# A change to a kernel

A Trainium2 kernel in Tile. Each change is traced through the code before it is run; then its result is given, and at the end why.

## The inputs

From the reference program:

~~~python
D_MODEL = 1024
BATCH = 1
SEQ = 512
DEPTH = 1
GRID_W = 64
CTX_LEN = 256
CONV_DIM = D_MODEL
CONV_WIDTH = 31
MLSTM_HEADS = 4
MLSTM_DIM = 2 * D_MODEL
MLSTM_HEAD_DIM = MLSTM_DIM // MLSTM_HEADS
QK_CONV_WIDTH = 5
CHUNK = 128
D_FF = 4 * D_MODEL
N_MOD = 6
EPS = 1e-6
M_INIT = -1e30
IN_SIZES = (CONV_DIM, CONV_DIM, MLSTM_DIM, MLSTM_DIM, MLSTM_DIM, MLSTM_DIM, 4 * MLSTM_HEADS, D_MODEL, D_MODEL)
IN_DIM = sum(IN_SIZES)
IN_SPLITS = tuple(sum(IN_SIZES[:i + 1]) for i in range(len(IN_SIZES) - 1))
kernel_name = 'hybrid_conformer_mlstm_prefix_dit'
_first_inputs = setup_inputs
_narrow_inputs = setup_inputs
~~~

The reference program's inputs, by name, type and shape:

~~~text
x: float32 [1, 512, 1024]
c: float32 [1, 1024]
ctx: float32 [1, 256, 1024]
c_ctx: float32 [1024]
w_mod: float32 [1, 1024, 6144]
b_mod: float32 [1, 6144]
norm1_g: float32 [1, 1024]
w_in: float32 [1, 1024, 12304]
mlstm_gate_b: float32 [1, 16]
qk_conv_w: float32 [1, 5, 4096]
conv_dw_w: float32 [1, 31, 1024]
conv_ln_g: float32 [1, 1024]
conv_ln_b: float32 [1, 1024]
w_conv_out: float32 [1, 1024, 1024]
mlstm_norm_g: float32 [1, 2048]
w_mlstm_out: float32 [1, 2048, 1024]
w_out: float32 [1, 1024, 1024]
norm2_g: float32 [1, 1024]
w_ff1: float32 [1, 1024, 4096]
w_ff2: float32 [1, 4096, 1024]
final_g: float32 [1024]
~~~

## The kernel

This version passes the check below. Parts that the changes do not touch are left out, as marked.

~~~python
from collections import deque
from contextlib import ExitStack
import concourse.bass as bass
from concourse import mybir
from concourse._compat import with_exitstack
from concourse.masks import make_identity
F32 = mybir.dt.float32
F32R = mybir.dt.float32r
AF = mybir.ActivationFunctionType
ALU = mybir.AluOpType
P = 128
D = 1024
KT = D // P
T = 512
C = 256
TOK = C + T
NT = T // P
H = 4
HD = 512
FF = 4096
NFF = FF // P
NS = 6
NX = 3
NE = 3
NWM = 4
LOWP = 800
EPS = 1e-6
NEG = -1e30
KS = HD ** -0.5
O_BM = 0
O_G1 = O_BM + 48
O_G2 = O_G1 + KT
O_LG = O_G2 + KT
O_LB = O_LG + KT
O_MG = O_LB + KT
O_GB = O_MG + 16
O_QK = O_GB + 1
O_DW = O_QK + 32 * 5
NCOL = O_DW + KT * 31
@with_exitstack
def block(ctx, tc, a, out):
    nc = tc.nc
    mm = nc.tensor.matmul
    cst = ctx.enter_context(tc.tile_pool(name="cst", bufs=1))
    wp = ctx.enter_context(tc.tile_pool(name="wp", bufs=4))
    hp = ctx.enter_context(tc.tile_pool(name="hp", bufs=8))
    dr = ctx.enter_context(tc.tile_pool(name="dr", bufs=1, space=bass.MemoryType.DRAM))
    col = cst.tile([P, NCOL], F32, name="col")
    ident = cst.tile([P, P], F32, name="ident")
    make_identity(nc, ident)
    ones = cst.tile([P, P], F32, name="ones")
    nc.gpsimd.memset(ones, 1.0)
    nhalf = cst.tile([P, 8], F32, name="nhalf")
    nc.gpsimd.memset(nhalf, -0.5)
    epsc = cst.tile([P, 1], F32, name="epsc")
    nc.gpsimd.memset(epsc, EPS)
    modc = cst.tile([P, 6, KT], F32, name="modc")
    affc = cst.tile([P, KT], F32, name="affc")
    zm = cst.tile([P, 8, 64], F32, name="zm")
    lns = [cst.tile([P, T], F32, name=f"lns{i}") for i in range(2)]
    def ccol(o, n=1):
        return col[:, o:o + n]
    def rstd_(dst, ms, n):
        nc.gpsimd.tensor_scalar(out=dst, in0=ms, scalar1=1.0, scalar2=EPS, op0=ALU.mult, op1=ALU.add)
        nc.gpsimd.tensor_tensor(out=dst, in0=dst, in1=nhalf[:, :n], op=ALU.pow)
    def rstd2(sq):
        nc.gpsimd.tensor_scalar(out=sq[:, 2:3], in0=sq[:, 0:1], scalar1=sq[:, 1:2], scalar2=EPS, op0=ALU.add, op1=ALU.add)
        nc.gpsimd.tensor_tensor(out=sq[:, 3:4], in0=sq[:, 2:3], in1=nhalf[:, :1], op=ALU.pow)
    def wraw(nm="wraw"):
        return wp.tile([P, D], F32, tag="wraw", name=nm, bufs=3)
    wlast = [None]
    mlast = [None]
    def wpiece(src, shape, scale=None, pin=lambda e, f: f()):
        k, n = shape
        raw = wraw()
        hi = wp.tile([P, D], F32R, tag="whi", name="whi")
        lo = wp.tile([P, D], F32R, tag="wlo", name="wlo")
        s = slice(0, k * n)
        nc.sync.dma_start(out=raw[:, s], in_=src)
        if scale is not None:
            nc.vector.tensor_tensor(out=raw, in0=raw, in1=scale, op=ALU.mult)
        pin("act", lambda: nc.scalar.copy(out=hi[:, s], in_=raw[:, s]))
        wlast[0] = pin("dve", lambda: nc.vector.tensor_tensor(out=lo[:, s], in0=raw[:, s], in1=hi[:, s].bitcast(F32),
                                                              op=ALU.subtract))
        return (hi[:, s].rearrange("p (k n) -> p k n", k=k), lo[:, s].rearrange("p (k n) -> p k n", k=k))
    def mm3(dst, l, r, start, stop):
        mm(dst, lhsT=l[0], rhs=r[0], start=start, stop=False)
        mm(dst, lhsT=l[0], rhs=r[1], start=False, stop=False)
        mlast[0] = mm(dst, lhsT=l[1], rhs=r[0], start=False, stop=stop)
    def split(hi, lo, src):
        nc.scalar.copy(out=hi, in_=src)
        return nc.vector.tensor_tensor(out=lo, in0=src, in1=hi.bitcast(F32), op=ALU.subtract)
    hT = [hp.tile([P, 2, TOK], F32R, tag="h", name=f"hT{k}") for k in range(KT)]
    def hsl(k, lo_, n):
        return hT[k][:, 0, lo_:lo_ + n], hT[k][:, 1, lo_:lo_ + n]
    def projT(dst, w, base, width):
        o = 0
        while o < width:
            n = min(512, width - o)
            for k in range(KT):
                mm3(dst[:, o:o + n], (w[0][:, k, :], w[1][:, k, :]), hsl(k, base + o, n), k == 0, k == KT - 1)
            o += n
    def projN(dsts, w, kp, base):
        for t, dst in enumerate(dsts):
            for kk in range(2):
                k = 2 * kp + kk
                mm3(dst, hsl(k, base + t * P, P), (w[0][:, kk, :], w[1][:, kk, :]), k == 0, k == KT - 1)
    cdr = dr.tile([KT, P, T], F32, name="cdr")
    hd = dr.tile([16, P, T], F32, name="hd")
    Hd = dr.tile([64, TOK], F32, name="Hd")
    sd = dr.tile([NS + NX + NE, P, T], F32, name="sd")
    queue = deque()
    def pump(n):
        while n > 0 and queue:
            queue.popleft()()
            n -= 1
    with ExitStack() as hs:
        hq2 = hs.enter_context(tc.tile_pool(name="hq2", bufs=2))
        hqa = hs.enter_context(tc.tile_pool(name="hqa", bufs=1))
        hq = hs.enter_context(tc.tile_pool(name="hq", bufs=1))
        p0s = ExitStack()
        p0 = p0s.enter_context(tc.tile_pool(name="p0", bufs=1))
        p0b = p0s.enter_context(tc.tile_pool(name="p0b", bufs=2))
        ps = ctx.enter_context(tc.tile_pool(name="ps", bufs=4, space=bass.MemoryType.PSUM))
        def bank(nm):
            return ps.tile([P, 512], F32, tag="b", name=nm, bufs=4)
        def bank_a(nm):
            return ps.tile([P, 512], F32, tag="a", name=nm, bufs=4)
        def crow(src, nm):
            r_ = p0.tile([P, D], F32, name=nm)
            nc.sync.dma_start(out=r_[0:1, :], in_=src)
            for n in range(2):
                nn = slice(n * 512, (n + 1) * 512)
                pc = bank("pcr")
                mm(pc, lhsT=ones[0:1, :], rhs=r_[0:1, nn], start=True, stop=True)
                slu = nc.scalar.activation(out=r_[:, nn], in_=pc, func=AF.Silu)
            return r_, slu
        pins = {}
        def pin(e, f):
            if e in pins:
                with tc.issue_after(pins[e].ins):
                    pins[e] = f()
            else:
                pins[e] = f()
            return pins[e]
        cL, pins["act"] = crow(a["c"][0:1, :], "cL")
        ssq = p0.tile([P, 6], F32, name="ssq")
        rs = p0.tile([P, 6], F32, name="rs")
        def xload(t):
            xt = p0.tile([P, D], F32, name=f"xt{t}")
            src = a["ctx"][t * P:(t + 1) * P, :] if t < 2 else a["x"][(t - 2) * P:(t - 1) * P, :]
            nc.sync.dma_start(out=xt, in_=src)
            return xt
        def xstat(t, xt, dve=False):
            junk = p0.tile([P, D], F32, tag=f"jnk{int(dve)}", name="junk")
            acc = ssq[:, t:t + 1]
            if dve:
                pin("dve", lambda: nc.vector.scalar_tensor_tensor(out=junk, in0=xt, scalar=1.0 / D, in1=xt, op0=ALU.mult,
                                                                  op1=ALU.mult, accum_out=acc))
            else:
                pin("act", lambda: nc.scalar.activation(out=junk, in_=xt, func=AF.Square, scale=1.0 / 32.0, accum_out=acc))
            rstd_(rs[:, t:t + 1], ssq[:, t:t + 1], 1)
        def xscale(t, xt, n):
            return nc.vector.tensor_scalar(out=xt[:, :n], in0=xt[:, :n], scalar1=rs[:, t:t + 1], scalar2=None,
                                           op0=ALU.mult)
        m1 = p0.tile([P, 2, KT, 2], F32, name="m1")
        def modload(j, parts=(1, 0)):
            r = {}
            for s in parts:
                raw = p0.tile([P, D], F32, tag="wm", name="wm", bufs=NWM)
                nc.sync.dma_start(out=raw, in_=a["wmt"][s, j])
                r[s] = raw
            return r
        def moddot1(j, c, cv, raw, s):
            return nc.vector.scalar_tensor_tensor(out=raw, in0=raw, scalar=1.0, in1=cv, op0=ALU.mult, op1=ALU.mult,
                                                  accum_out=m1[:, c, j, s:s + 1])
        def moddot(j, c, cv, raws=None):
            raws = raws or modload(j)
            for s in (1, 0):
                moddot1(j, c, cv, raws[s], s)
            modaff(j, c)
        def modaff(j, c):
            for s in (1, 0):
                nc.vector.tensor_scalar(out=m1[:, c, j, s:s + 1], in0=m1[:, c, j, s:s + 1],
                                        scalar1=ccol(O_BM + s * KT + j), scalar2=None, op0=ALU.add)
            return nc.vector.tensor_scalar(out=m1[:, c, j, 1:2], in0=m1[:, c, j, 1:2], scalar1=1.0,
                                           scalar2=ccol(O_G1 + j), op0=ALU.add, op1=ALU.mult)
        def hmake(j, c, pt, tl, o, p=lambda e, f: f()):
            n = len(tl) * P
            for i, xt in enumerate(tl):
                p("pe", lambda: nc.tensor.transpose(pt[:, i * P:(i + 1) * P], xt[:, j * P:(j + 1) * P], ident))
            hf = p0b.tile([P, T], F32, tag="hf", name="hf")
            hi, lo = hT[j][:, 0, o:o + n], hT[j][:, 1, o:o + n]
            p("act", lambda: nc.scalar.activation(out=hf[:, :n], in_=pt[:, :n], func=AF.Identity,
                                                  scale=m1[:, c, j, 1:2], bias=m1[:, c, j, 0:1]))
            p("act", lambda: nc.scalar.copy(out=hi, in_=hf[:, :n]))
            p("dve", lambda: nc.vector.tensor_tensor(out=lo, in0=hf[:, :n], in1=hi.bitcast(F32), op=ALU.subtract))
        xl = [xload(t + 2) for t in range(NT)]
        nc.sync.dma_start(out=col, in_=a["col"])
        raw0 = modload(0)
        for t in range(NT):
            xstat(t + 2, xl[t], t % 2 == 1)
        for t in range(NT - 1):
            pin("dve", lambda: xscale(t + 2, xl[t], 3 * P))
        pin("dve", lambda: moddot1(0, 0, cL, raw0[1], 1))
        pin("dve", lambda: xscale(NT + 1, xl[NT - 1], 3 * P))
        pin("dve", lambda: moddot1(0, 0, cL, raw0[0], 0))
        pin("dve", lambda: modaff(0, 0))
        sacc = [(bank_a if i < 4 else bank)("sacc") for i in range(NS)]
        off = lambda e, f: f()
        def products(j, w, rng):
            for i in rng:
                mm3(sacc[i], (w[0][:, i, :], w[1][:, i, :]), hsl(j, C, T), j == 0, j == KT - 1)
            pins["pe"] = mlast[0]
        def xrest(t):
            x_ = xl[t][:, 3 * P:]
            pin("act", lambda: nc.scalar.activation(out=x_, in_=x_, func=AF.Copy, scale=rs[:, t + 2:t + 3]))
        wn = wpiece(a["was"][0], (NS, P), pin=pin)
        hmake(0, 0, bank("pt"), xl, C, pin)
        for j in range(KT):
            w = wn
            if j < KT - 1:
                wn = wpiece(a["was"][j + 1], (NS, P), pin=off if j else pin)
                moddot(j + 1, 0, cL)
            if j == 0:
# ... lines 226 to 228 left out
            if j < KT - 1:
                hmake(j + 1, 0, bank("pt"), xl, C, (lambda e, f: pin(e, f) if e == "pe" else f()) if j else pin)
            if j == 0:
                xrest(2)
                xrest(3)
            products(j, w, range(NS // 2, NS))
        xc = [xload(t) for t in range(2)]
        for t in range(2):
            junk = p0.tile([P, D], F32, tag="jnk0", name="junk")
            nc.scalar.activation(out=junk, in_=xc[t], func=AF.Square, scale=1.0 / 32.0, accum_out=ssq[:, t:t + 1])
            rstd_(rs[:, t:t + 1], ssq[:, t:t + 1], 1)
            xscale(t, xc[t], D)
        cC, _ = crow(a["cc"][0:1, :], "cC")
        for i in range(NS):
            so = p0b.tile([P, T], F32, tag="hf", name="so")
            nc.scalar.activation(out=so, in_=sacc[i], func=AF.Sigmoid)
            nc.sync.dma_start(out=sd[i], in_=so)
        side = deque()
        def tick():
            if side:
                side.popleft()()
        def ctxpart(j):
            moddot(j, 1, cC)
            hmake(j, 1, bank("ptc"), xc, 0)
        for j in range(KT):
            side.append(lambda j=j: ctxpart(j))
        pools = {}
        def gates():
            with tc.tile_pool(name="p1", bufs=1) as p1:
                w = wpiece(a["wg"], (KT, P))
                Gc, Gl = bank_a("Gc"), bank_a("Gl")
                projT(Gc, w, 0, C)
                projT(Gl, w, C, T)
                msk = p1.tile([64, TOK], F32, name="msk")
                nc.sync.dma_start(out=msk, in_=a["msk"])
                one64 = p1.tile([64, TOK], F32, name="one64")
                nc.gpsimd.memset(one64, 1.0)
                Gs = p1.tile([P, TOK], F32, name="Gs")
                for r in range(4):
                    R = slice(32 * r, 32 * r + 32)
                    st = slice(None, None, -1) if r % 2 else slice(None)
                    gb = col[R, O_GB:O_GB + 1]
                    nc.scalar.activation(out=Gs[R, 0:C][:, st], in_=Gc[R, 0:C], func=AF.Identity, bias=gb)
                    nc.scalar.activation(out=Gs[R, C:TOK][:, st], in_=Gl[R, :], func=AF.Identity, bias=gb)
                zi = p1.tile([64, TOK], F32, name="zi")
                nc.scalar.copy(out=zi, in_=Gs[64:128, :])
                zf = Gs[0:64, :]
                L = p1.tile([64, TOK], F32, name="L")
                nc.vector.scalar_tensor_tensor(out=L, in0=zf, scalar=-1.0, in1=zf, op0=ALU.mult, op1=ALU.min)
                nc.scalar.activation(out=L, in_=L, func=AF.Exp)
                nc.scalar.activation(out=L, in_=L, func=AF.Ln, bias=ones[0:64, 0:1])
                nc.vector.scalar_tensor_tensor(out=L, in0=zf, scalar=0.0, in1=L, op0=ALU.min, op1=ALU.subtract)
                LM = p1.tile([64, TOK], F32, name="LM")
                nc.vector.tensor_tensor(out=LM, in0=L, in1=msk, op=ALU.mult)
                Fr = p1.tile([64, TOK], F32, name="Fr")
                Qp = p1.tile([64, TOK + 2], F32, name="Qp")
                Mx = p1.tile([64, TOK], F32, name="Mx")
                nc.gpsimd.memset(Qp, 0.0)
                nc.vector.tensor_tensor_scan(out=Mx, data0=L, data1=zi, initial=NEG, op0=ALU.add, op1=ALU.max)
                nc.vector.tensor_tensor_scan(out=Fr, data0=one64, data1=LM, initial=0.0, op0=ALU.mult, op1=ALU.add)
                nc.vector.tensor_tensor(out=LM, in0=L, in1=LM, op=ALU.subtract)
                nc.vector.tensor_tensor_scan(out=Qp[:, 1:TOK + 1][:, ::-1], data0=one64, data1=LM[:, ::-1],
                                             initial=0.0, op0=ALU.mult, op1=ALU.add)
                nc.vector.tensor_tensor(out=zi, in0=zi, in1=Fr, op=ALU.subtract)
                Hs = p1.tile([64, TOK], F32, name="Hs")
                Z = p1.tile([64, 2, T], F32, name="Z")
# ... lines 295 to 299 left out
                def finish():
                    pz = bank("pz")
                    for i in range(8):
                        nc.tensor.transpose(pz[:, i * 64:(i + 1) * 64], Z[:, i // 4, (i % 4) * P:(i % 4 + 1) * P],
                                            ident[0:64, 0:64])
                    nc.scalar.copy(out=zm.rearrange("p a b -> p (a b)"), in_=pz)
                return finish, p1
        def qk_tile(h, i, which, hi, lo):
            f = (16 if which == "k" else 0) + 4 * h + i
            w = wpiece(a["wqk"][f], (KT, P))
            raw = hq2.tile([P, 774], F32, tag="craw", name="craw")
            acc = hq2.tile([P, 770], F32, tag="cacc", name="cacc")
# ... lines 312 to 337 left out
        def glu_steps(j):
            up = hq2.tile([P, 8, 94], F32, tag="up", name="up")
            u = up[:, :, 15:79]
            def step(s):
                w = wpiece(a["wglu"][s, j], (KT, P))
                pg = bank("pg")
                projT(pg, w, C, T)
                pv = pg.rearrange("p (r c) -> p r c", r=8)
                if s:
                    nc.gpsimd.memset(up[:, :, 0:15], 0.0)
                    nc.gpsimd.memset(up[:, :, 79:94], 0.0)
                    nc.scalar.activation(out=u, in_=pv, func=AF.Sigmoid)
                else:
                    nc.vector.tensor_tensor(out=u, in0=pv, in1=u, op=ALU.mult)
                    conv31(j, up)
                tick()
            return [lambda: step(1), lambda: step(0)]
        def glu_tile(j):
            for st in glu_steps(j):
                st()
        def conv31(j, up):
            acc = hqa.tile([P, T], F32, tag="ca", name="ca", bufs=2)
            accv = acc.rearrange("p (r c) -> p r c", r=8)
            def tap(d):
                w_ = ccol(O_DW + 31 * j + d)
                if d == 0:
                    nc.scalar.activation(out=accv, in_=up[:, :, 0:64], func=AF.Copy, scale=w_)
                else:
                    nc.vector.scalar_tensor_tensor(out=accv, in0=up[:, :, d:d + 64], scalar=w_, in1=accv,
                                                   op0=ALU.mult, op1=ALU.add)
# ... lines 368 to 371 left out
        ln = {"m0": hqa.tile([P, T], F32, name="lnm0"), "s1": lns[0], "s2": lns[1]}
        def lnstat(j, acc, sq):
            if j == 0:
                pm0 = bank("pm0")
# ... lines 376 to 386 left out
        def lnfinish():
            mu, rv = ln["s1"], ln["s2"]
            p1_, p2_ = bank("ps1"), bank("ps2")
            mm(p1_, lhsT=ones, rhs=ln["s1"], start=True, stop=True)
            mm(p2_, lhsT=ones, rhs=ln["s2"], start=True, stop=True)
            nc.scalar.activation(out=mu, in_=p1_, func=AF.Copy, scale=1.0 / D)
            sq = hq2.tile([P, T], F32, tag="cacc", name="sq")
            nc.scalar.activation(out=sq, in_=mu, func=AF.Square)
            nc.vector.scalar_tensor_tensor(out=rv, in0=p2_, scalar=1.0 / D, in1=sq, op0=ALU.mult, op1=ALU.subtract)
            nc.vector.tensor_scalar(out=rv, in0=rv, scalar1=0.0, scalar2=None, op0=ALU.max)
            nc.scalar.activation(out=rv, in_=rv, func=AF.Sqrt, bias=epsc)
            nc.vector.reciprocal(out=rv, in_=rv)
        def ab_early(i):
            w = wpiece(a["wab"][i - NS], (KT, P))
            pg = bank("pab")
            projT(pg, w, C, T)
            so = hq2.tile([P, T], F32, tag="cacc", name="so")
            nc.scalar.activation(out=so, in_=pg, func=AF.Sigmoid)
            nc.sync.dma_start(out=sd[i], in_=so)
            tick()
        def k_proj(h):
            khi = pools["kv"].tile([P, 4, TOK], F32R, tag="kvh", name="khi")
            klo = pools["kv"].tile([P, 4, TOK], F32R, tag="kvl", name="klo")
            for i in range(4):
                qk_tile(h, i, "k", khi, klo)
            return khi, klo
        def q_proj(h):
            qhi = hq.tile([P, 4, T], F32R, tag="qh", name="qhi")
            qlo = hq.tile([P, 4, T], F32R, tag="ql", name="qlo")
            for i in range(4):
                qk_tile(h, i, "q", qhi, qlo)
            return qhi, qlo
        def p5_steps(h):
            sg = hq.tile([P, NT, HD], F32, tag="sg", name="sg")
            acc = []
            def step(kp):
                if kp == 0:
                    acc.extend(bank("p5") for _ in range(NT))
                projN(acc, wpiece(a["wp5"][h, kp], (2, HD)), kp, C)
                if kp == 3:
                    for t in range(NT):
                        nc.scalar.copy(out=sg[:, t, :], in_=acc[t])
            return sg, deque([lambda kp=kp: step(kp) for kp in range(4)])
        def attend(h, he, he2, khi, klo, qhi, qlo, more, mid):
            sg, p5 = p5_steps(h)
            def scores(t):
                sp = bank_a("spc"), bank_a("spl")
                tt = slice(t * P, (t + 1) * P)
                for x_, (o, n) in enumerate(((0, C), (C, T))):
                    for i in range(4):
                        mm3(sp[x_][:, :n], (qhi[:, i, tt], qlo[:, i, tt]),
                            (khi[:, i, o:o + n], klo[:, i, o:o + n]), i == 0, i == 3)
                return sp
# ... lines 440 to 443 left out
            for t in range(NT):
# ... lines 445 to 454 left out
                den = he2.tile([P, 4], F32, tag="den", name="den")
                E = []
                for d in range(2):
                    r = 32 * d + 4 * t + h
                    e = pools["E"].tile([P, TOK], F32, tag=f"E{d}", name=f"E{d}")
                    if d == 0:
                        nc.sync.dma_start(out=e[:, :dg + P], in_=Hd[r:r + 1, :dg + P].to_broadcast([P, dg + P]))
                    else:
                        nc.sync.dma_start(out=e[:, :C], in_=Hd[r:r + 1, T:TOK].to_broadcast([P, C]))
                        nc.sync.dma_start(out=e[:, dg:], in_=Hd[r:r + 1, t * P:T].to_broadcast([P, TOK - dg]))
                    sgn = 1 - 2 * d
                    nc.gpsimd.affine_select(out=e[:, dg:dg + P], in_=e[:, dg:dg + P], pattern=[[-sgn, P]],
                                            compare_op=ALU.is_ge, fill=NEG, base=0, channel_multiplier=sgn)
                    for o, n in ((0, dg + P),) if d == 0 else rng[1]:
                        nc.scalar.activation(out=e[:, o:o + n], in_=e[:, o:o + n], func=AF.Exp, bias=zm[:, t, r:r + 1])
                    for n_, (o, n) in enumerate(rng[d]):
                        nc.vector.scalar_tensor_tensor(out=e[:, o:o + n], in0=sp[n_][:, o - C * n_:o - C * n_ + n], scalar=KS,
                                                       in1=e[:, o:o + n], op0=ALU.mult, op1=ALU.mult,
                                                       accum_out=den[:, 2 * d + n_:2 * d + n_ + 1])
                    E.append(e)
                nc.vector.tensor_tensor(out=den[:, 0:3:2], in0=den[:, 0:3:2], in1=den[:, 1:4:2], op=ALU.add)
                dn = he2.tile([P, 2], F32, tag="dn", name="dn")
                nc.vector.scalar_tensor_tensor(out=dn, in0=den[:, 0:3:2], scalar=-1.0, in1=den[:, 0:3:2],
                                               op0=ALU.mult, op1=ALU.max)
                r = 4 * t + h
                nc.vector.tensor_tensor(out=dn, in0=dn, in1=zm[:, 4 + t, r:r + 33:32], op=ALU.max)
                nc.vector.reciprocal(out=dn, in_=dn)
                pm_ = he.tile([P, TOK], F32, tag="pm_", name="pm_")
                nc.vector.tensor_scalar(out=pm_[:, :dg + P], in0=E[0][:, :dg + P], scalar1=dn[:, 0:1],
                                        scalar2=None, op0=ALU.mult)
                for o, n in ((0, C), (dg, P)):
                    nc.vector.scalar_tensor_tensor(out=pm_[:, o:o + n], in0=E[1][:, o:o + n], scalar=dn[:, 1:2],
                                                   in1=pm_[:, o:o + n], op0=ALU.mult, op1=ALU.add)
                if t < NT - 1:
                    nc.vector.tensor_scalar(out=pm_[:, dg + P:], in0=E[1][:, dg + P:], scalar1=dn[:, 1:2],
                                            scalar2=None, op0=ALU.mult)
                if t < 2:
                    pth = he.tile([P, 6, P], F32R, tag=f"pth{t}", name="pth")
                    ptl = he.tile([P, 6, P], F32R, tag=f"ptl{t}", name="ptl")
                else:
                    if t == 2:
                        pth2 = hq.tile([P, 2, 6, P], F32R, tag="qh", name="pth2")
                        ptl2 = hq.tile([P, 2, 6, P], F32R, tag="ql", name="ptl2")
                    pth, ptl = pth2[:, t - 2], ptl2[:, t - 2]
                for hf in range(2):
                    tp = bank("tp")
                    for j in range(3):
                        jj = 3 * hf + j
                        nc.tensor.transpose(tp[:, j * P:(j + 1) * P], pm_[:, jj * P:(jj + 1) * P], ident)
                    js = slice(3 * hf, 3 * hf + 3)
                    split(pth[:, js, :], ptl[:, js, :], tp[:, :384].rearrange("p (j t) -> p j t", j=3))
                Ps.append((pth, ptl))
            pump(9)
            nc.scalar.activation(out=sg, in_=sg, func=AF.Sigmoid)
            vhi = pools["kv"].tile([P, 6, HD], F32R, tag="kvh", name="vhi")
            vlo = pools["kv"].tile([P, 6, HD], F32R, tag="kvl", name="vlo")
            pv = [(bank_a if j < 2 else bank)("pv") for j in range(6)]
            for kp in range(4):
                projN(pv, wpiece(a["wv"][h, kp], (2, HD)), kp, 0)
            for j in range(6):
                split(vhi[:, j, :], vlo[:, j, :], pv[j])
            def store(t, hm):
                st = he.tile([P, HD], F32, tag="st", name="st")
                nc.vector.transpose(out=st, in_=hm)
                for i in range(4):
                    nc.sync.dma_start(
                        out=hd[4 * h:4 * h + 4, :, t * P + 32 * i:t * P + 32 * i + 32].rearrange(
                            "k (b r) c -> r (k b) c", r=32),
                        in_=st[32 * i:32 * i + 32, :].rearrange("r (b c) -> r b c", c=32))
            for t in range(NT):
                po = bank("po")
                for j in range(6):
                    mm3(po, (Ps[t][0][:, j, :], Ps[t][1][:, j, :]), (vhi[:, j, :], vlo[:, j, :]), j == 0, j == 5)
                hm = he2.tile([P, HD], F32, tag="hm", name="hm")
                sq = he2.tile([P, 2], F32, tag="sq", name="sq")
                nc.scalar.activation(out=hm, in_=po, func=AF.Square, scale=HD ** -0.5, accum_out=sq[:, 0:1])
                rstd_(sq[:, 1:2], sq[:, 0:1], 1)
                nc.vector.scalar_tensor_tensor(out=hm, in0=po, scalar=sq[:, 1:2], in1=sg[:, t, :],
                                               op0=ALU.mult, op1=ALU.mult)
                store(t, hm)
                if mid and t == 1:
                    mid()
            pump(9)
        glu_tile(0)
        for i in range(NS, NS + NX):
            ab_early(i)
        qh = q_proj(0)
        while side:
            tick()
        p0s.close()
        pools["kv"] = hs.enter_context(tc.tile_pool(name="kvp", bufs=1))
        fin, _ = gates()
        kh = k_proj(0)
        fin()
        he = hs.enter_context(tc.tile_pool(name="he", bufs=1))
        he2 = hs.enter_context(tc.tile_pool(name="he2", bufs=2))
        pools["E"] = hs.enter_context(tc.tile_pool(name="heE", bufs=2))
        def lnend():
            pump(9)
            lnfinish()
        for h in range(H):
            if h:
                kh = k_proj(h)
                if h == H - 1:
                    glu_tile(7)
                qh = q_proj(h)
            if h < H - 1:
                attend(h, he, he2, *kh, *qh, lambda: glu_steps(2 * h + 1), None)
            else:
                attend(h, he, he2, *kh, *qh,
                              lambda: [lambda i=i: ab_early(i) for i in range(NS + NX, NS + NX + NE)], lnend)
            if h < H - 1:
                glu_tile(2 * h + 2)
    with ExitStack() as fs:
        ma = fs.enter_context(tc.tile_pool(name="ma", bufs=1))
        mp = fs.enter_context(tc.tile_pool(name="mp", bufs=16))
        m1p = fs.enter_context(tc.tile_pool(name="m1p", bufs=1))
        m2p = fs.enter_context(tc.tile_pool(name="m2p", bufs=3))
        m3p = fs.enter_context(tc.tile_pool(name="m3p", bufs=1))
        def big(shape, dt, nm):
            return ma.tile(shape, dt, tag="big", name=nm)
        def m4(shape, dt, nm):
            return mp.tile(shape, dt, tag="m", name=nm, bufs=8)
        def s2(nm, dt=F32):
            return mp.tile([P, T], dt, tag="s", name=nm, bufs=16)
        def h6(shape, dt, nm):
            return hp.tile(shape, dt, tag="h", name=nm)
        def t2(nm, n=T):
            return m2p.tile([P, n], F32, tag="t2", name=nm)
        cvb = big([P, KT, T], F32, "cv")
        cv = [cvb[:, j, :] for j in range(KT)]
        for j in range(KT):
            nc.sync.dma_start(out=cv[j], in_=cdr[j])
        cB = m3p.tile([P, D], F32, tag="r1", name="cB")
        nc.sync.dma_start(out=cB, in_=a["c"][0:1, :].to_broadcast([P, D]))
        nc.scalar.activation(out=cB, in_=cB, func=AF.Silu)
        mods = deque((ch, j) for ch in (2, 3, 4, 5) for j in range(KT))
        mraw = deque()
        def modfetch():
            if mods:
                ch, j = mods.popleft()
                raw = wp.tile([P, D], F32, tag="wm", name="wmt", bufs=2)
                nc.gpsimd.dma_start(out=raw, in_=a["wmt"][ch, j])
                mraw.append((ch, j, raw))
        def mod(after=None):
            if not mraw:
                return
            ch, j, raw = mraw.popleft()
            with tc.issue_after((after or wlast[0]).ins):
                nc.vector.scalar_tensor_tensor(out=raw, in0=raw, scalar=1.0, in1=cB, op0=ALU.mult, op1=ALU.mult,
                                               accum_out=modc[:, ch, j:j + 1])
            if j == KT - 1:
                nc.vector.tensor_tensor(out=modc[:, ch, :], in0=modc[:, ch, :], in1=ccol(O_BM + ch * KT, KT),
                                        op=ALU.add)
            modfetch()
        modfetch()
        modfetch()
        for j in range(KT):
            nc.vector.tensor_tensor(out=cv[j], in0=cv[j], in1=lns[0], op=ALU.subtract)
            nc.vector.tensor_tensor(out=cv[j], in0=cv[j], in1=lns[1], op=ALU.mult)
            lsilu = nc.scalar.activation(out=cv[j], in_=cv[j], func=AF.Silu, scale=ccol(O_LG + j), bias=ccol(O_LB + j))
        sig = [s2(f"sig{i}") for i in range(16)]
        for i in range(NS + NX + NE):
            nc.sync.dma_start(out=sig[i], in_=sd[i])
        def ab_tile(i):
            w = wpiece(a["wab"][i - NS], (KT, P))
            pg = bank("pab")
            projT(pg, w, C, T)
            with tc.issue_after(lsilu.ins):
                nc.scalar.activation(out=sig[i], in_=pg, func=AF.Sigmoid)
        for i in range(NS + NX + NE, 16):
            ab_tile(i)
            mod()
        act = []
        for j in range(KT):
            aj = m4([P, 2, T], F32R, "act")
            split(aj[:, 0, :], aj[:, 1, :], cv[j])
            act.append(aj)
        hm_ = []
        def hmload(k):
            if k == 0:
                hb = big([P, KT, 2, T], F32R, "hmT")
                hm_.extend(hb[:, i, :, :] for i in range(KT))
            if k >= KT:
                hm_.append(h6([P, 2, T], F32R, "hmT"))
            raw = t2("hraw")
            nc.sync.dma_start(out=raw, in_=hd[k])
            nc.scalar.activation(out=hm_[k][:, 0, :], in_=raw, func=AF.Copy, scale=ccol(O_MG + k))
            nc.vector.scalar_tensor_tensor(out=hm_[k][:, 1, :], in0=raw, scalar=ccol(O_MG + k),
                                           in1=hm_[k][:, 0, :].bitcast(F32), op0=ALU.mult, op1=ALU.subtract)
        for k in range(16):
            queue.append(lambda k=k: hmload(k))
        def row(src, r_, after=None):
            pr = bank("pr")
            with tc.issue_after((after or mlast[0]).ins):
                nc.tensor.transpose(pr[0:KT, 0:P], src, ident)
            t_ = t2("rowt", P)
            nc.scalar.copy(out=t_[0:KT, :], in_=pr[0:KT, 0:P])
            rd = dr.tile([KT, P], F32, name="rowd")
            nc.sync.dma_start(out=rd, in_=t_[0:KT, :])
            nc.sync.dma_start(out=r_, in_=rd.rearrange("j p -> (j p)")[None, :].to_broadcast([P, D]))
            return r_
        for j in range(KT):
# ... lines 658 to 662 left out
            pump(2)
            mod()
        ga1 = row(modc[:, 2, :], m1p.tile([P, D], F32, tag="r2", name="ga1"))
        yT = []
        ws = []
        for j in range(KT):
            pc = bank("pym")
            for s in range(2):
# ... lines 671 to 674 left out
                if s == 0:
                    mod()
            if j == KT - 1:
                ws = [wpiece(a["wo"][k], (1, D), ga1) for k in range(2)]
            y_ = sig[KT + j]
            nc.vector.tensor_tensor(out=y_, in0=pc, in1=y_, op=ALU.mult)
            nc.vector.tensor_tensor(out=y_, in0=y_, in1=sig[j], op=ALU.add)
            yt = m4([P, 2, T], F32R, "yT")
            split(yt[:, 0, :], yt[:, 1, :], y_)
            yT.append(yt)
            mod()
            if j == 6:
                nc.vector.tensor_scalar(out=affc, in0=modc[:, 4, :], scalar1=1.0, scalar2=None, op0=ALU.add)
                nc.vector.tensor_tensor(out=affc, in0=affc, in1=ccol(O_G2, KT), op=ALU.mult)
        x1 = []
        for t in range(NT):
            x_ = h6([P, D], F32, "x1")
            nc.sync.dma_start(out=x_, in_=a["x"][t * P:(t + 1) * P, :])
            x1.append(x_)
        aff2 = row(affc, h6([P, D], F32, "aff2"))
        sh2 = row(modc[:, 3, :], h6([P, D], F32, "sh2"))
        po = [(bank_a if i < 4 else bank)("pwo") for i in range(8)]
        NP1 = 5
        for k in range(KT):
            if k >= 2:
                ws.append(wpiece(a["wo"][k], (1, D), ga1))
            w = ws[k]
            if k < NP1:
                for t in range(NT):
                    tt = slice(t * P, (t + 1) * P)
                    for n in range(2):
                        nn = slice(n * 512, (n + 1) * 512)
                        mm3(po[2 * t + n], (yT[k][:, 0, tt], yT[k][:, 1, tt]), (w[0][:, 0, nn], w[1][:, 0, nn]),
                            k == 0, False)
        def w1first(i):
            raw = wraw()
            nc.sync.dma_start(out=raw, in_=a["w1"][i])
            hl = [[], []]
            for n in range(2):
                nn = slice(n * 512, (n + 1) * 512)
                hi, lo = s2("w1h", F32R), s2("w1l", F32R)
                split(hi, lo, raw[:, nn])
                for p_, x_ in ((0, hi), (1, lo)):
                    hl[p_] += [x_[:, k * P:(k + 1) * P] for k in range(4)]
            return hl
        w1 = [w1first(i) for i in range(4)]
        h2T = big([P, 2, KT, T], F32R, "h2T")
        sqs = [m2p.tile([P, 4], F32, name=f"ss{t}", bufs=1) for t in range(NT)]
        xhs = {}
        tlast = [None]
        def last_part(t):
            tt = slice(t * P, (t + 1) * P)
            for n in range(2):
                nn = slice(n * 512, (n + 1) * 512)
                for k in range(NP1, KT):
                    w = ws[k]
                    mm3(po[2 * t + n], (yT[k][:, 0, tt], yT[k][:, 1, tt]), (w[0][:, 0, nn], w[1][:, 0, nn]),
                        False, k == KT - 1)
                nc.vector.tensor_tensor(out=x1[t][:, nn], in0=po[2 * t + n], in1=x1[t][:, nn], op=ALU.add)
                nc.scalar.activation(out=po[2 * t + n], in_=x1[t][:, nn], func=AF.Square, scale=1.0 / 32.0,
                                     accum_out=sqs[t][:, n:n + 1])
            rstd2(sqs[t])
            return mlast[0]
        def scaled(t, hf):
            hh = slice(hf * 512, (hf + 1) * 512)
            xh = xhs[t, hf] = t2("xh")
            nc.vector.scalar_tensor_tensor(out=xh, in0=x1[t][:, hh], scalar=sqs[t][:, 3:4], in1=aff2[:, hh],
                                           op0=ALU.mult, op1=ALU.mult)
            nc.vector.tensor_tensor(out=xh, in0=xh, in1=sh2[:, hh], op=ALU.add)
        def turned(t, after):
            tt = slice(t * P, (t + 1) * P)
            for hf in range(2):
                pt = bank_a("pt2")
                with tc.issue_after(after.ins):
                    for k in range(4):
                        nc.tensor.transpose(pt[:, k * P:(k + 1) * P], xhs[t, hf][:, k * P:(k + 1) * P], ident)
                ptv = pt.rearrange("p (k t) -> p k t", k=4)
                kk = slice(4 * hf, 4 * hf + 4)
                tlast[0] = split(h2T[:, 0, kk, tt], h2T[:, 1, kk, tt], ptv)
        last_part(0)
        scaled(0, 0)
        scaled(0, 1)
        last_part(1)
        scaled(1, 0)
        turned(0, last_part(2))
        scaled(1, 1)
        l3 = last_part(3)
        scaled(2, 0)
        turned(1, l3)
        def rest(after):
            scaled(2, 1)
            scaled(3, 0)
            turned(2, after)
            scaled(3, 1)
            turned(3, after)
        NG = 8
        fg = m3p.tile([P, D], F32, tag="r1", name="fg")
        nc.sync.dma_start(out=fg, in_=a["fg"][0:1, :].to_broadcast([P, D]))
        def w1load(g):
            r = []
            for i in range(4):
                w = wpiece(a["w1"][4 * g + i], (KT, P))
                r.append([[w[p_][:, k, :] for k in range(KT)] for p_ in range(2)])
                mod(tlast[0])
            return r
        def ff1(g, ws):
            r = []
            pfs = []
            if g == 0:
                pfs = [bank("pf") for _ in range(4)]
            for o, n in ((0, 256), (256, 256)) if g == 0 else ():
                if o:
                    rest(mlast[0])
                for i in range(4):
                    for k in range(KT):
                        mm3(pfs[i][:, o:o + n], (ws[i][0][k], ws[i][1][k]),
                            (h2T[:, 0, k, o:o + n], h2T[:, 1, k, o:o + n]), k == 0, k == KT - 1)
            for i in range(4):
                w = ws[i]
                if g == 0:
                    pf = pfs[i]
                else:
                    pf = bank("pf")
                    for k in range(KT):
                        mm3(pf, (w[0][k], w[1][k]), (h2T[:, 0, k, :], h2T[:, 1, k, :]), k == 0, k == KT - 1)
                rl = t2("rl")
                nc.scalar.activation(out=rl, in_=pf, func=AF.Relu)
                nc.scalar.activation(out=rl, in_=rl, func=AF.Square)
                ft = h6([P, 2, T], F32R, "fT") if g % 2 == 0 else m4([P, 2, T], F32R, "fT")
                split(ft[:, 0, :], ft[:, 1, :], rl)
                r.append(ft)
            return r
        def w2load(g):
            r = []
            for i in range(4):
                raw = wraw("w2raw")
                nc.sync.dma_start(out=raw, in_=a["w2"][4 * g + i])
                nc.vector.tensor_tensor(out=raw, in0=raw, in1=ga2, op=ALU.mult)
                hi = m4([P, D], F32R, "w2h")
                nc.scalar.copy(out=hi, in_=raw)
                lo = []
                for n in range(2):
                    nn = slice(n * 512, (n + 1) * 512)
                    l_ = s2("w2l", F32R)
                    nc.vector.tensor_tensor(out=l_, in0=raw[:, nn], in1=hi[:, nn].bitcast(F32), op=ALU.subtract)
                    lo.append(l_)
                r.append((hi, lo))
            return r
        def ff2(g, ft, w2):
            for t in range(NT):
                tt = slice(t * P, (t + 1) * P)
                if g == NG - 1:
                    sq = m2p.tile([P, 4], F32, tag="ss", name="ss")
                for n in range(2):
                    nn = slice(n * 512, (n + 1) * 512)
                    pf = bank("pf2")
                    for i in range(4):
                        mm3(pf, (ft[i][:, 0, tt], ft[i][:, 1, tt]), (w2[i][0][:, nn], w2[i][1][n]), i == 0, i == 3)
                    nc.vector.tensor_tensor(out=x1[t][:, nn], in0=pf, in1=x1[t][:, nn], op=ALU.add)
                    if g == NG - 1:
                        xh = t2("xh")
                        nc.scalar.activation(out=xh, in_=x1[t][:, nn], func=AF.Square, scale=1.0 / 32.0,
                                             accum_out=sq[:, n:n + 1])
                        nc.vector.tensor_tensor(out=x1[t][:, nn], in0=x1[t][:, nn], in1=fg[:, nn], op=ALU.mult)
                if g == NG - 1:
                    rstd2(sq)
                    for n in range(2):
                        nn = slice(n * 512, (n + 1) * 512)
                        if n:
                            nc.vector.tensor_scalar(out=x1[t][:, nn], in0=x1[t][:, nn], scalar1=sq[:, 3:4],
                                                    scalar2=None, op0=ALU.mult)
                        else:
                            nc.scalar.activation(out=x1[t][:, nn], in_=x1[t][:, nn], func=AF.Copy, scale=sq[:, 3:4])
                        nc.sync.dma_start(out=out[t * P:(t + 1) * P, nn], in_=x1[t][:, nn])
        prev = None
        for g in range(NG):
            ft = ff1(g, w1)
            m_ = mlast[0]
            if g + 1 < NG:
                w1 = w1load(g + 1)
            if g == 0:
                ga2 = row(modc[:, 5, :], m1p.tile([P, D], F32, tag="r2", name="ga2"), m_)
            if prev is not None:
                ff2(*prev)
            w2 = w2load(g)
            prev = (g, ft, w2)
        ff2(*prev)
def _layout(np, i):
    x = np.ascontiguousarray
    f = {k: np.asarray(v) for k, v in i.items()}
    w_in = f["w_in"][0]
    d = {"x": x(f["x"][0]), "ctx": x(f["ctx"][0]), "c": x(f["c"]), "fg": x(f["final_g"][None, :])}
    def cols(v, n=P):
        return v.reshape(-1, n).T
    def tiles(w, n):
        k, m = w.shape
        return x(w.reshape(k // P, P, m // n, n).transpose(2, 1, 0, 3))
    gcol = np.zeros(P, np.int64)
    for r in range(P):
        kind = 1 if r < 64 else 0
        dirn = (r // 32) % 2
        gcol[r] = dirn * 8 + kind * 4 + r % 4
# ... lines 877 to 879 left out
    d["col"] = x(np.concatenate([
        cols(f["b_mod"][0]), cols(f["norm1_g"][0]), cols(f["norm2_g"][0]), cols(f["conv_ln_g"][0]),
        cols(f["conv_ln_b"][0]), cols(f["mlstm_norm_g"][0]), gb[gcol][:, None], qw, dw], axis=1))
    wm = f["w_mod"][0]
    d["wmt"] = x(wm.T.reshape(6, KT, P, D))
    d["cc"] = x(f["c_ctx"][None, :])
    d["wg"] = x(tiles(w_in[:, 10240:10256][:, gcol], P)[0].reshape(P, -1))
    d["wglu"] = tiles(w_in[:, 0:2048], P).reshape(2, KT, P, -1)
    d["wqk"] = tiles(w_in[:, 2048:6144], P).reshape(32, P, -1)
    def nat(w):
        return x(w.reshape(4, 2, P, H, HD).transpose(3, 0, 2, 1, 4).reshape(H, 4, P, -1))
    d["wv"] = nat(w_in[:, 6144:8192])
    d["wp5"] = nat(w_in[:, 8192:10240])
# ... lines 893 to 910 left out
def build(shapes):
    import concourse.bacc as bacc
    import concourse.tile as tile
    nc = bacc.Bacc("TRN2", target_bir_lowering=False, num_devices=1, dynamic_dma_scratch_size=4096)
    aps = {k: nc.dram_tensor(f"in_{k}", s, F32, kind="ExternalInput").ap() for k, s in shapes.items()}
    out = nc.dram_tensor("out_0_dram", (T, D), F32, kind="ExternalOutput").ap()
    with tile.TileContext(nc) as tc:
        block(tc, aps, out)
    return nc
def kernel(**inputs):
    import numpy as np
    from concourse.bass_utils import run_bass_kernel_spmd
    d = _layout(np, inputs)
    nc = build({k: v.shape for k, v in d.items()})
    r = run_bass_kernel_spmd(nc, [{f"in_{k}": v for k, v in d.items()}], core_ids=[0])
    return np.asarray(r.results[0]["out_0_dram"]).reshape(1, T, D)
~~~

## The check

Each version is built for the chip and then run in the instruction-level simulator with its race detector on. The run must end, and the outputs must be finite and agree with the reference within bounds. A version can fail by a data race, a semaphore race, a deadlock, NaN or inf, wrong values, a read of memory that it has not written, or a refusal by the build. The simulator fills memory that was never written with NaN and refuses most reads of bytes that still belong to an earlier tile. Tile gives a tile its slot at its first write; tiles of one tag take their slots in the order in which the code first writes them, while other ready work may be reordered; a deadlock over slots is found when the kernel is built.

## Change 1, to the kernel above

~~~diff
--- before.py
+++ after.py
@@ -20,8 +20,8 @@
 FF = 4096
 NFF = FF // P
 NS = 6
-NX = 3
-NE = 3
+NX = 5
+NE = 2
 NWM = 4
 LOWP = 800
 EPS = 1e-6
@@ -238,7 +238,9 @@
             nc.scalar.activation(out=junk, in_=xc[t], func=AF.Square, scale=1.0 / 32.0, accum_out=ssq[:, t:t + 1])
             rstd_(rs[:, t:t + 1], ssq[:, t:t + 1], 1)
             xscale(t, xc[t], D)
-        cC, _ = crow(a["cc"][0:1, :], "cC")
+        cC = p0.tile([P, D], F32, name="cC")
+        nc.sync.dma_start(out=cC, in_=a["cc"][0:1, :].to_broadcast([P, D]))
+        nc.scalar.activation(out=cC, in_=cC, func=AF.Silu)
         for i in range(NS):
             so = p0b.tile([P, T], F32, tag="hf", name="so")
             nc.scalar.activation(out=so, in_=sacc[i], func=AF.Sigmoid)
@@ -514,13 +516,22 @@
             for j in range(6):
                 split(vhi[:, j, :], vlo[:, j, :], pv[j])
             def store(t, hm):
-                st = he.tile([P, HD], F32, tag="st", name="st")
+                st = he2.tile([P, HD], F32, tag="st", name="st")
+                if h == H - 1:
+                    th = bank_a("th")
+                    for i in range(4):
+                        nc.tensor.transpose(th[:, i * P:(i + 1) * P], hm[:, i * P:(i + 1) * P], ident)
+                    nc.scalar.copy(out=st, in_=th)
+                    nc.sync.dma_start(out=hd[4 * h:4 * h + 4, :, t * P:(t + 1) * P].rearrange("i p t -> p i t"),
+                                      in_=st.rearrange("p (i t) -> p i t", i=4))
+                    return
                 nc.vector.transpose(out=st, in_=hm)
                 for i in range(4):
                     nc.sync.dma_start(
                         out=hd[4 * h:4 * h + 4, :, t * P + 32 * i:t * P + 32 * i + 32].rearrange(
                             "k (b r) c -> r (k b) c", r=32),
                         in_=st[32 * i:32 * i + 32, :].rearrange("r (b c) -> r b c", c=32))
+            pend = None
             for t in range(NT):
                 po = bank("po")
                 for j in range(6):
@@ -531,11 +542,16 @@
                 rstd_(sq[:, 1:2], sq[:, 0:1], 1)
                 nc.vector.scalar_tensor_tensor(out=hm, in0=po, scalar=sq[:, 1:2], in1=sg[:, t, :],
                                                op0=ALU.mult, op1=ALU.mult)
-                store(t, hm)
+                if h < H - 1:
+                    store(t, hm)
+                elif pend:
+                    store(*pend)
+                pend = (t, hm)
                 if mid and t == 1:
                     mid()
             pump(9)
-        glu_tile(0)
+            if h == H - 1:
+                store(*pend)
         for i in range(NS, NS + NX):
             ab_early(i)
         qh = q_proj(0)
@@ -552,19 +568,20 @@
         def lnend():
             pump(9)
             lnfinish()
+        glus = iter(range(KT))
         for h in range(H):
             if h:
                 kh = k_proj(h)
-                if h == H - 1:
-                    glu_tile(7)
+                if h == 1 or h == H - 1:
+                    glu_tile(next(glus))
                 qh = q_proj(h)
             if h < H - 1:
-                attend(h, he, he2, *kh, *qh, lambda: glu_steps(2 * h + 1), None)
+                attend(h, he, he2, *kh, *qh, lambda: glu_steps(next(glus)), None)
             else:
                 attend(h, he, he2, *kh, *qh,
                               lambda: [lambda i=i: ab_early(i) for i in range(NS + NX, NS + NX + NE)], lnend)
             if h < H - 1:
-                glu_tile(2 * h + 2)
+                glu_tile(next(glus))
     with ExitStack() as fs:
         ma = fs.enter_context(tc.tile_pool(name="ma", bufs=1))
         mp = fs.enter_context(tc.tile_pool(name="mp", bufs=16))
@@ -694,7 +711,7 @@
         aff2 = row(affc, h6([P, D], F32, "aff2"))
         sh2 = row(modc[:, 3, :], h6([P, D], F32, "sh2"))
         po = [(bank_a if i < 4 else bank)("pwo") for i in range(8)]
-        NP1 = 5
+        NP1 = 4
         for k in range(KT):
             if k >= 2:
                 ws.append(wpiece(a["wo"][k], (1, D), ga1))
@@ -722,7 +739,7 @@
         sqs = [m2p.tile([P, 4], F32, name=f"ss{t}", bufs=1) for t in range(NT)]
         xhs = {}
         tlast = [None]
-        def last_part(t):
+        def last_part(t, between=None):
             tt = slice(t * P, (t + 1) * P)
             for n in range(2):
                 nn = slice(n * 512, (n + 1) * 512)
@@ -733,6 +750,8 @@
                 nc.vector.tensor_tensor(out=x1[t][:, nn], in0=po[2 * t + n], in1=x1[t][:, nn], op=ALU.add)
                 nc.scalar.activation(out=po[2 * t + n], in_=x1[t][:, nn], func=AF.Square, scale=1.0 / 32.0,
                                      accum_out=sqs[t][:, n:n + 1])
+                if n == 0 and between:
+                    between()
             rstd2(sqs[t])
             return mlast[0]
         def scaled(t, hf):
@@ -758,15 +777,16 @@
         scaled(1, 0)
         turned(0, last_part(2))
         scaled(1, 1)
-        l3 = last_part(3)
+        last_part(3, lambda: turned(1, mlast[0]))
         scaled(2, 0)
-        turned(1, l3)
-        def rest(after):
-            scaled(2, 1)
-            scaled(3, 0)
-            turned(2, after)
-            scaled(3, 1)
-            turned(3, after)
+        scaled(2, 1)
+        def rest(i):
+            if i == 1:
+                scaled(3, 0)
+                turned(2, mlast[0])
+            elif i == 2:
+                scaled(3, 1)
+                turned(3, mlast[0])
         NG = 8
         fg = m3p.tile([P, D], F32, tag="r1", name="fg")
         nc.sync.dma_start(out=fg, in_=a["fg"][0:1, :].to_broadcast([P, D]))
@@ -783,12 +803,12 @@
             if g == 0:
                 pfs = [bank("pf") for _ in range(4)]
             for o, n in ((0, 256), (256, 256)) if g == 0 else ():
-                if o:
-                    rest(mlast[0])
                 for i in range(4):
                     for k in range(KT):
                         mm3(pfs[i][:, o:o + n], (ws[i][0][k], ws[i][1][k]),
                             (h2T[:, 0, k, o:o + n], h2T[:, 1, k, o:o + n]), k == 0, k == KT - 1)
+                    if not o:
+                        rest(i)
             for i in range(4):
                 w = ws[i]
                 if g == 0:
@@ -832,20 +852,25 @@
                         mm3(pf, (ft[i][:, 0, tt], ft[i][:, 1, tt]), (w2[i][0][:, nn], w2[i][1][n]), i == 0, i == 3)
                     nc.vector.tensor_tensor(out=x1[t][:, nn], in0=pf, in1=x1[t][:, nn], op=ALU.add)
                     if g == NG - 1:
-                        xh = t2("xh")
-                        nc.scalar.activation(out=xh, in_=x1[t][:, nn], func=AF.Square, scale=1.0 / 32.0,
+                        if n == 0:
+                            xo = h6([P, D], F32, "xo")
+                        nc.vector.tensor_tensor(out=xo[:, nn], in0=x1[t][:, nn], in1=fg[:, nn], op=ALU.mult)
+                        nc.scalar.activation(out=pf, in_=x1[t][:, nn], func=AF.Square, scale=1.0 / 32.0,
                                              accum_out=sq[:, n:n + 1])
-                        nc.vector.tensor_tensor(out=x1[t][:, nn], in0=x1[t][:, nn], in1=fg[:, nn], op=ALU.mult)
+                        if n == 0:
+                            nc.vector.tensor_scalar(out=sq[:, 2:3], in0=sq[:, 0:1], scalar1=EPS, scalar2=None,
+                                                    op0=ALU.add)
                 if g == NG - 1:
-                    rstd2(sq)
+                    nc.scalar.activation(out=sq[:, 3:4], in_=sq[:, 1:2], func=AF.Sqrt, bias=sq[:, 2:3])
+                    nc.vector.reciprocal(out=sq[:, 3:4], in_=sq[:, 3:4])
                     for n in range(2):
                         nn = slice(n * 512, (n + 1) * 512)
                         if n:
-                            nc.vector.tensor_scalar(out=x1[t][:, nn], in0=x1[t][:, nn], scalar1=sq[:, 3:4],
+                            nc.scalar.activation(out=xo[:, nn], in_=xo[:, nn], func=AF.Copy, scale=sq[:, 3:4])
+                        else:
+                            nc.vector.tensor_scalar(out=xo[:, nn], in0=xo[:, nn], scalar1=sq[:, 3:4],
                                                     scalar2=None, op0=ALU.mult)
-                        else:
-                            nc.scalar.activation(out=x1[t][:, nn], in_=x1[t][:, nn], func=AF.Copy, scale=sq[:, 3:4])
-                        nc.sync.dma_start(out=out[t * P:(t + 1) * P, nn], in_=x1[t][:, nn])
+                        (nc.scalar if n else nc.sync).dma_start(out=out[t * P:(t + 1) * P, nn], in_=xo[:, nn])
         prev = None
         for g in range(NG):
             ft = ff1(g, w1)
~~~

### Trace

1. The diff, hunk by hunk.
 - `NX = 5`, `NE = 2`: sizes `sd` (13 rows instead of 12) and sets the ranges of both `ab_early` loops, the `sig` load and the `ab_tile` loop.
 - `cC`: a broadcast DMA into `p0`, then Silu, replacing `crow`.
 - `store`: `st` moves from `he` to `he2`. The last head uses tensor transposes into `bank_a("th")` and stores one tile late through `pend`.
 - `glu_tile(0)` is removed, and `glus` hands out the indices.
 - `NP1 = 4`: four `wo` pieces stay for `last_part`.
 - `last_part(..., between)` and `rest(i)`: the transposes of `xh` move, touching tags `t2`, `a` and `b`.
 - Last `ff2`: `xo` from `h6`, Square into `pf`, Sqrt and reciprocal, half of the output DMAs on the ACT queue.

2. Gate rows. The early calls cover i = 6..10, then 11 and 12, and `sd[0..5]` come from the `sacc` loop. `for i in range(NS + NX + NE)` loads rows 0..12, all 13 stored. `ab_tile` takes 13, 14 and 15, so all 16 `sig` tiles are written once. The weight index `i - NS` runs 0..9 in all. Row indexing holds.

3. Does the side queue still drain? It holds eight `ctxpart`. Five `ab_early` calls tick five, and `while side: tick()` takes whatever remains before `p0s.close()`. Closed by that loop.

4. The `ab_tile` loop also carries `mod()`, so shrinking it removes a side effect. How many `mod()` calls precede each reader of `modc`? `mods` holds 4 × 8 = 32 pieces in order ch 2, 3, 4, 5, and two `modfetch()` calls prime `mraw`. Each `mod()` consumes one and fetches one.
 - `ab_tile` loop: 3 calls (it was 4).
 - The conv output loop: 8 calls, total 11 (was 12). `row(modc[:, 2, :])` needs 8, which is met.
 - The `pym` loop: `if s == 0: mod()` plus the `mod()` after `yT.append`, 2 per j. After j = 6: 11 + 14 = 25. `affc` reads ch 4, which needs 24, so it is met with one to spare.
 - After j = 7: 11 + 16 = 27 (was 28). `row(modc[:, 3, :])` needs 16, met.

5. The last reader is `ga2 = row(modc[:, 5, :], ...)` at g = 0. Between the `pym` loop and it, `w1first` makes no `mod` call, nor do `last_part`, `scaled`, `turned` and `rest`. `ff1(0, w1)` makes none either. `w1load(1)` makes four, through `mod(tlast[0])` for i = 0..3. The total is 27 + 4 = 31; before the change it was 28 + 4 = 32, exactly the queue's length. Piece 31 (ch = 5, j = 7) is therefore not consumed when `row` is traced.

6. Could hidden lines supply the missing call? Lines 658 to 662 and 671 to 674 are left out. Each gap ends just before a printed `mod()` or `if s == 0: mod()`. Each is the size of a weight load and its matmuls, and the passing total without hidden calls comes to exactly 32. A hidden call cannot be excluded by print, but that exact fit argues against one.

7. What does `row` read then? `modc` is `cst.tile([P, 6, KT])`, and no memset of it is printed. `modc[:, 5, 0:7]` has the accumulated dot products. The bias add over `modc[:, ch, :]` is under `if j == KT - 1`, so it has not run either. `mod` call 32 comes from `w1load(2)` in trip g = 1, traced later than the read. Tile therefore orders that write after the read and cannot move it ahead.

8. Following it: the transpose puts `modc[:, 5, 7]` in row 7 of `pr`. `t_`, `rowd` and the broadcast carry it to `ga2[:, 896:1024]`. `w2load(0)` multiplies `raw` by `ga2`, the matmuls of `ff2` put it in columns 896..1023 of every token, and `x1` and the row's square sum take it. With the never-written column holding NaN, NaN appears on the way. The other seven blocks would also lack their bias.

9. The kept `wo` pieces: `whi` and `wlo` have 4 buffers. `ws[4..7]` are held together. `ws[7]` takes the slot of `ws[3]`, whose last reader is in the k = 3 trip, before it. Four fit with no waiting cycle.

10. `t2` has 3 slots. (0,0), (0,1), (1,0) fill them, and (1,1) waits for the first half of `turned(0)`. (2,0) takes (0,1)'s slot, and (2,1) waits for (1,0), read by `turned(1)` already traced inside `last_part(3)`. (3,0) takes (1,1)'s slot; (3,1) follows (2,0), freed by `turned(2)`. No cycle. `pt2` uses tag `a`, vacated by `po[0..3]`, while `pfs` use tag `b`, so the two do not block each other.

11. `rest(1)` and `rest(2)` write `h2T` columns 256..511 by the end of i = 2. The first half reads only columns 0..255, from `turned(0)` and `turned(1)`. The second half is traced after both. Its `start=True` clears the bank's written bits, not the data, as the Trainium skill's PSUM page states. The first half's groups are already complete.

12. Late store: at t = 1 `hm` 0 and 1 fill two slots, `store(0)` then frees the first for t = 2. `th[:, i*P:]` is the transpose of feature block i, so `st[p, i, t]` matches `hd[4h+i, p, t]`. The final `store(*pend)` covers t = 3. All four are written before the `hmload` reads in trace order.

13. GLU indices: h = 0 takes 0, 1; h = 1 takes 2, 3, 4; h = 2 takes 5, 6; h = 3 takes 7, if `more` is called once per head. That call is in left-out lines of `attend`. The old lambda likewise produced one odd index per head.

14. The tail: `xo` needs four `h` slots at g = 7. `x1` holds four, and group 7's `fT` comes from `m4`, so the slots of group 6 are free after `ff2(6)`. Square writes fp32 to PSUM, legal for ScalarE. sqrt(`sq1` + (`sq0` + EPS)) then reciprocal is the right norm, and each `sq` column is written before it is read. The `cC` DMA covers all 128 partitions before Silu. `st` in two buffers adds 2 KiB per partition; the full total cannot be formed from the print.

15. Weighing: slots, banks, indices and operands hold as far as printed. The one fault is the count of 31 against 32 in front of `ga2`, independent of schedule. It should show as NaN arising from the never-written `modc[:, 5, 7]`. A report naming it as an unwritten read is the close second. The remaining doubt is a hidden `mod()` call.

Verdict before the run: it produces NaN or inf (chance of passing: 6 in 100).

### Result

The version produced NaN or inf.

~~~text
NonfiniteError: pr_8458 has 128 nan elements, 12.5%
~~~

## Trying a fix

Steps 4, 5 and 7 found this fault. `pr[0:KT, 0:P]` has 8 × 128 = 1024 elements, so 128 NaN, 12.5%, is one row: `modc[:, 5, 7]`, the missing piece 32. One more `mod()` after the `ab_tile` loop restores every later count.

~~~diff
--- before.py
+++ after.py
@@ -643,4 +643,5 @@
             ab_tile(i)
             mod()
+        mod()
         act = []
         for j in range(KT):
~~~

The loop and the added call make 4, then 8, 16 and 4 follow, so all 32 pieces and the bias add of chunk 5 precede `ga2`. Later counts equal those of the passing version. Two calls now follow the last `ab_tile`, but `wm` has two buffers and its load waits only for an earlier `mod`, so no cycle arises. The main risk is a second fault in the reworked tail or late store, hidden until now. Chance of passing: 88 in 100.

The patched version passed the check.

The pass confirms that one more `mod()` ahead of the `ga2` row removes the NaN; the patched version was not run on a chip. The patch cures the fault and gives up no part of the change. The run does not prove the call's place: one before `ga2 = row(...)` would also make the count 32. The reworked tail and the late store passed only with the rest, so neither is proven alone.

## Why change 1 failed

The rule comes from the code: `row` copies what the writes traced before it leave in `modc`, and a write traced later is ordered after that read. Before the change, the fourth trip of the `ab_tile` loop protected `ga2`, since its `mod()` brought the calls up to the length of `mods`. A chip would be harmed (not run): the last block of `ga2` would come from leftover bytes, and the other seven from sums without their bias.

The trace in hindsight. Steps 4 and 5 decided it by counting calls against pieces, and steps 7 and 8 followed the unwritten column to the row that the result reports. Step 6 slips in one detail, since lines 658 to 662 end before `pump(2)`, with `mod()` one line later. It also rested on left-out lines and argued from an exact fit; one added `mod()` passing the check bears that argument out. Step 13 leaned on unprinted lines of `attend` too. The patched version keeps the slot, bank, late-store and GLU changes of steps 9 to 14, so its pass clears them together, and for the simulator only.

To carry over. When a change alters a loop's trip count, list the side calls in its body that consume a fixed queue and recount them up to each reader of the queue's results. Here one `mod()` fewer left `modc[:, 5, 7]` unwritten when `row` read it.
